# A change to a kernel

A Trainium2 kernel in raw Bass. Each change is traced through the code before it is run; then its result is given, and at the end why.

## The inputs

From the reference program:

~~~python
D_MODEL = 2048
BATCH = 1
SEQ = 256
DEPTH = 1
GRID_W = 64
CTX_LEN = 256
EPS = 1e-6
RWKV_HEADS = 16
RWKV_HEAD = 64
RWKV_DIM = RWKV_HEADS * RWKV_HEAD
DECAY_LORA = 96
AAA_LORA = 96
GATE_LORA = 256
N_DIR = 2
DECAY_SCALE = math.exp(-0.5)
LNX_EPS = 64e-5
MLA_HEADS = 16
Q_LORA = 512
KV_LORA = 512
QK_NOPE = 128
QK_ROPE = 64
V_HEAD = 128
ROPE_THETA = 10000.0
ATTN_SCALE = (QK_NOPE + QK_ROPE) ** -0.5
Q_BLOCK = 128
D_FF = 5632
CONV_W = 3
N_BRANCH = 2
RWKV_IN = 3 * RWKV_DIM + N_DIR * DECAY_LORA + N_DIR * AAA_LORA + GATE_LORA
MLA_IN = Q_LORA + KV_LORA + QK_ROPE
GATE_IN = N_BRANCH * D_MODEL
D_IN = RWKV_IN + MLA_IN + GATE_IN
RWKV_SPLITS = [RWKV_DIM, 2 * RWKV_DIM, 3 * RWKV_DIM,
               3 * RWKV_DIM + N_DIR * DECAY_LORA,
               3 * RWKV_DIM + N_DIR * (DECAY_LORA + AAA_LORA)]
DEPTH_2 = 2
D_POOL = D_MODEL // 2
D_ATTN = D_MODEL // 2
D_MIX = D_POOL + D_ATTN
POOL_WINDOWS = (2, 4, 8, 16)
N_POOL_GROUPS = len(POOL_WINDOWS)
O_POOL_V = 0
def setup_inputs(seed=0):
    out = dict(first_inputs(seed))
    for name, value in second_inputs(seed + 1).items():
        if name != "x":
            out[name + "_2"] = value
    return out
def setup_inputs(seed=0):
    import zlib
    import numpy as np
    out = dict(_drawn_inputs(seed))
    spreads = {}
    factors = {'norm_mix_pre': 4.66,
     'norm_mix_post': 8.0,
     'norm_ffn_pre': 6.715,
     'norm_ffn_post': 8.0,
     'rwkv_k_k': 46.211,
     'rwkv_k_a': 6.018,
     'rwkv_lnx_w': 38.494,
     'rwkv_lnx_b': 37.079,
     'mla_q_norm': 8.0,
     'mla_kv_norm': 8.0,
     'gate_b': 8.0,
     'ffn_conv_b': 8.0,
     'norm_w_2': 4.159,
     'pool_scale_2': 6.495,
     'q_norm_w_2': 8.0,
     'k_norm_w_2': 8.0,
     'lambda_q1_2': 3.711,
     'lambda_k1_2': 23.709,
     'lambda_k2_2': 7.969,
     'subln_w_2': 42.324}
    for name, (base, spread) in spreads.items():
        noise = np.random.default_rng([zlib.crc32(name.encode()), seed]).standard_normal(out[name].shape)
        drawn = base * np.exp(spread * noise) if base else spread * noise
        out[name] = __import__('jax').numpy.asarray(drawn.astype(out[name].dtype))
    for name, factor in factors.items():
        out[name] = (out[name] * factor).astype(out[name].dtype)
    return out
~~~

## The kernel

This version passes the check below. Parts that the changes do not touch are left out, as marked.

~~~python
from contextlib import ExitStack
import numpy as np
import concourse.bass as bass
from concourse import mybir
F32 = mybir.dt.float32
F32R = mybir.dt.float32r
ACT = mybir.ActivationFunctionType
ALU = mybir.AluOpType
AX = mybir.AxisListType
P = 128
D = 2048
DC = D // P
TOK = 256
T2 = 2 * TOK
N = 512
EPS = 1e-6
RW = 1024
LORA = 96
MLA0 = 3 * RW + 4 * LORA + 256
# ... lines 20 to 29 left out
HL = 4
LA = 3
# ... lines 32 to 38 stand in the diff
for _l in range(2):
    PHASES += [(f"poolv{_l}", 2, 16, 4, 3), (f"qkv{_l}", 2, 48, 12, 9), (f"poolg{_l}", 2, 16, 4, 3),
# ... lines 41 to 50 left out
C0, B0, D1 = _bases()
# ... lines 52 to 54 left out
RED_MID = RED_EARLY + 8 * RED_GATE + 4 * RED_WOUT
RED_ALL = RED_MID + 10 * RED_FFN
# ... lines 57 to 64 left out
VCOLS = _o
# ... lines 66 to 68 left out
COFF, _o = {}, 0
for _n, _w in CONST:
# ... lines 71 to 76 stand in the diff
    HOFF[_n] = _o
    _o += _w
# ... lines 79 to 81 left out
def constants():
# ... lines 83 to 98 left out
    put("eps", np.tile(np.array([[EPS, LNX_EPS]], np.float32), (P, 1)))
# ... lines 100 to 102 left out
    rot = np.zeros((P, P), np.float32)
# ... lines 104 to 118 left out
    first = [masks[0], masks[0].T]
# ... lines 120 to 129 left out
def head_constants():
    c = np.zeros((P, HCOLS), np.float32)
    half, row = np.arange(P) // 64, np.arange(P) % 32
    for i, n in enumerate("qk"):
        c[np.arange(P), HOFF["sum_" + n] + 2 * i + half] = 1
        c[:, HOFF["spread_" + n]:HOFF["spread_" + n] + P] = row[:, None] == 2 * i + half[None, :]
    c[:, HOFF["sum_o"]] = 1
    c[:, HOFF["spread_o"]:HOFF["spread_o"] + P] = (row == 0)[:, None]
    return c
def at(labels, label, it=0, base=0):
# ... lines 140 to 142 left out
        self.eng, self.sem, self.n, self.it, self.per, self.n0 = eng, sem, 0, 0, 0, 0
    def then(self, ins):
        ins.then_inc(self.sem, 1)
        self.n += 1
        self.eng.wait_ge(self.sem, self.it * self.per + self.n)
    def loop(self, it, per):
        self.it, self.per, self.n0 = it, per, self.n
# ... lines 150 to 152 left out
        self.it, self.per = 0, 0
def build(nc, A, out):
    ctx = ExitStack()
    with ctx:
        def sem(name):
            return ctx.enter_context(nc.semaphore(name))
        SBUF0 = 16512
        def sb(name, shape, kb, dt=F32):
            return nc.alloc_sbuf_tensor_at(name, shape, dt, offset=SBUF0 + int(kb * 1024))
        psum = ctx.enter_context(nc.psum_tensor("psum", [P, 8, 512], F32))
        PS = [psum[:, i, :] for i in range(8)]
        raw = sb("raw", [P, RAW, 2, N], 0)
        whi = sb("whi", [P, HL, N], 16, F32R)
        wlo = sb("wlo", [P, HL, N], 24, F32R)
# ... lines 167 to 173 stand in the diff
        vec = sb("vec", [P, VCOLS], 64.75)
        mod1 = sb("mod1", [P, 96, 2], 67)
        mod2 = sb("mod2", [P, 96, 2], 67.75)
        gain = sb("gain", [P, DC, 2], 68.5)
        cT = sb("cT", [P, 2, DC, 2], 68.75)
# ... lines 179 to 181 left out
        smx = sb("smx", [P, 16], 69.375)
# ... lines 183 to 193 stand in the diff
        cqlo = sb("cqlo", [P, 4, TOK], D0 + 84, F32R)
        kpe = sb("kpe", [P, T2], D0 + 88)
        oT = sb("oT", [P, 16, TOK], D0 + 90)
        ckv = sb("ckv", [P, 4, T2], D0 + 106)
        cq = sb("cq", [P, 4, TOK], D0 + 114)
        nsq1 = sb("nsq1", [P, 2, T2], D0 + 118)
        nrs1 = sb("nrs1", [P, T2], D0 + 122)
        nap1 = sb("nap1", [P, 3, T2], D0 + 124)
        ropet = sb("ropet", [P, 2, TOK], D0 + 135)
# ... lines 203 to 207 left out
        qpad = sb("qpad", [P, 2, TOK], D0 + 117)
# ... lines 209 to 277 left out
        x1 = sb("x1", [P, DC, TOK], D0 + 88)
# ... lines 279 to 281 left out
        ge = sb("ge", [P, 4, TOK], D0 + 4.25)
# ... lines 283 to 289 stand in the diff
        nrs6 = sb("nrs6", [P, T2], D0 + 74)
# ... lines 291 to 305 left out
        stmp = sb("stmp", [P, 2, T2], D0 + 96)
# ... lines 307 to 313 stand in the diff
        def H(name, rows=slice(0, P)):
            return hcon[rows, HOFF[name]:HOFF[name] + dict(HEAD_CONST)[name]]
        def V(name, i=0, n=1):
            return vec[:, VOFF[name] + i:VOFF[name] + i + n]
        def Vd(name, i, n=1):
            return vec[:, bass.ds(VOFF[name] + i, n)]
# ... lines 320 to 326 stand in the diff
        w_used = sem("w_used")
# ... lines 328 to 334 stand in the diff
        mod_ready = sem("mod_ready")
        sc_zero = sem("sc_zero")
        red_in = [sem(f"red_in{i}") for i in range(2)]
        red_done = sem("red_done")
        cond_in = sem("cond_in")
        cond_ready = sem("cond_ready")
# ... lines 341 to 348 stand in the diff
        n_f32 = sem("n_f32")
        n_hi = sem("n_hi")
        n_lo = sem("n_lo")
        dve_own = sem("dve_own")
        act_own = sem("act_own")
        mla_pe = sem("mla_pe")
# ... lines 355 to 361 stand in the diff
        MLA_ACT = ["exp0", "exp1", "exp2", "pT0", "exp3", "pT1", "pT2", "pT3"]
# ... lines 363 to 398 left out
        x1_in = sem("x1_in")
# ... lines 400 to 406 left out
        crow_in = sem("crow_in")
# ... lines 408 to 417 left out
        sg_done = sem("sg_done")
# ... lines 419 to 425 stand in the diff
        QK_HEADS = [0, 4, 1, 5, 2, 6, 3, 7]
# ... lines 427 to 447 left out
        nsq_of = [nsq0, nsq1, nsq1, nsq3, nsq3, nsq3, nsq6, nsq6]
        nrs_of = [nrs0, nrs1, nrs2, nrs3, nrs3, nrs3, nrs6, nrs6]
# ... lines 450 to 456 stand in the diff
        x2_keep = nc.dram_tensor("x2_keep", (P, DC, T2), F32, kind="Internal").ap()
        block = ctx.enter_context(nc.Block())
        @block.sync
        def _(sp):
            def seg(view, c0, lc0, nch):
                for r in range(nch // 2):
                    lc = lc0 + 2 * r
                    src = view(r)
                    c = c0 + lc
                    if not isinstance(c, int) or c >= 2 * RAW:
# ... lines 467 to 494 stand in the diff
                seg(cols(A["w_uq"], cq_, 384), C0["mla"] + it * 8, 4, 4)
            with sp.Fori(0, 4) as it:
                col = sp.snap(it * N + RW)
                seg(cols(w_in, col), C0["kv"] + it * 16, 0, 16)
            with sp.Fori(0, 2) as it:
                col = sp.snap(it * N)
# ... lines 501 to 503 left out
            with sp.Fori(0, 8) as it:
                col = sp.snap(it * N + GATE0)
                seg(cols(w_in, col), C0["gate"] + it * 16, 0, 16)
            for name, w in (("rproj", "w_rwkv_proj"), ("mproj", "w_mla_proj"), ("wout", "w_out")):
                n = 8 if name == "rproj" else 16
                with sp.Fori(0, 4) as it:
                    col = sp.snap(it * N)
# ... lines 511 to 517 left out
            with sp.Fori(0, 10) as it:
                c = C0["ffn"] + it * 48
                col, r0, r1 = sp.snap(it * N + N), sp.snap(it * N), sp.snap(it * N + 256)
# ... lines 521 to 524 left out
            for l in range(2):
                w = A["w_in_2"][l]
                def pairs(name, col0):
                    with sp.Fori(0, 2) as it:
                        col = sp.snap(it * N + col0)
                        seg(cols(w, col), C0[f"{name}{l}"] + it * 16, 0, 16)
                pairs("poolv", 0)
                with sp.Fori(0, 2) as it:
                    c = C0[f"qkv{l}"] + it * 48
                    cq_, ck, cv = sp.snap(it * N + 2048), sp.snap(it * N + 3072), sp.snap(it * N + 4096)
                    for i, col in enumerate((cq_, ck, cv)):
                        seg(cols(w, col), c, 16 * i, 16)
                pairs("poolg", 1024)
                pairs("attng", 5120)
# ... lines 539 to 553 stand in the diff
                        pool.wait_ge(red_done, 2 * m - 2)
                    pool.dma_start(red_raw[m % 2][:, :], A["w_adaT"][m // 2 * P:m // 2 * P + P, m % 2 * HALF:m % 2 * HALF + HALF]).then_inc(red_in[m % 2], 16)
            def ada_half(w, col, it, j, kh):
                c = 8 * j + kh
                if not isinstance(it, int) or it > 0 or c >= ADA_RAW:
                    pool.wait_ge(ada_used, 24 * it + c - ADA_RAW + 1 + 8 * ADA_HEAD)
# ... lines 560 to 566 stand in the diff
            pool.sem_inc(sh_free, 1)
# ... lines 568 to 650 left out
            pool.wait_ge(ada_used, 8 * (ADA_HEAD + 24))
# ... lines 652 to 654 left out
            pool.wait_ge(o_in, 16)
# ... lines 656 to 673 stand in the diff
                pool.dma_start(x2_keep, xall[:, :, :]).then_inc(x2_saved, 16)
                pool.wait_ge(x2_saved, 16 * l + 16)
                pool.wait_ge(n_lo, (3 + l) * DC + 8)
                pool.dma_start(pw[:, :, :, :], A["pool_w"][l].rearrange("g (k p) n -> p g k n", p=P)).then_inc(pw_in, 16)
                pool.wait_ge(pw_in, 16 * l + 16)
                pool.wait_ge(at_dve[l], 2 * len(AT_DVE[l]))
                pool.dma_start(xall[:, :, :], x2_keep).then_inc(x2_in, 16)
                pool.wait_ge(x2_in, 16 * l + 16)
        @block.tensor
        def _(pe):
            def ada_mm(kh, src):
                for kk in range(2):
                    for nh in range(2):
                        t = 32 * (2 * kk + nh)
                        mm = pe.matmul(PS[4][t:t + 32, 0:256], sc[:, 2 * kh + kk, :], src[:, kk, nh * 256:nh * 256 + 256],
                                       start=(kh == 0), stop=(kh == 7), tile_position=(0, t))
                mm.then_inc(ada_used, 1)
# ... lines 691 to 696 left out
            def ada_final(g, cond):
                pe.wait_ge(ada_out, g + 1)
                for m in range(4):
                    mm = pe.matmul(PS[4][:, 256 + 2 * m:258 + 2 * m], ada_sb[:, (m % 2) * P:(m % 2) * P + P],
                                   C("sel", 4 * cond + 2 * (m // 2), 4 * cond + 2 * (m // 2) + 2), start=True, stop=True)
                mm.then_inc(ada_fin, 1)
            def seg(c0, lc0, nch, b0, nblk, product, each=True, ready=None, between=None, parts=None):
                for k in range(nch):
                    slot = (lc0 + k) % HL
                    pe.wait_ge(w_lo, c0 + lc0 + k + 1)
                    if ready is not None:
                        pe.wait_ge(n_lo, ready + k + 1)
                    if parts and k % parts[1] == 0:
                        pe.wait_ge(s_lo, parts[0] + k // parts[1] + 1)
                    for m in range(nblk):
                        if k == 0 and callable(each):
                            each(m)
                        elif k == 0 and each:
                            pe.wait_ge(blk_free, b0 + m - 3)
                        pairs, dst, first = product(m, k, slot)
                        for i, (l, r) in enumerate(pairs):
                            mm = pe.matmul(dst, l, r, start=(k == 0 and i == 0 and first), stop=(k == nch - 1 and i == 2),
                                           skip_group_check=True)
                        if k == nch - 1 and m < nblk - 1:
                            mm.then_inc(blk_done, 1)
                    mm.then_inc(w_used, 1)
                    if between:
                        between(k)
            def rows(xhi, xlo, T, bank=0):
                def product(m, k, slot):
                    wh, wl = whi[:, slot, m * P:m * P + P], wlo[:, slot, m * P:m * P + P]
                    return [(wh, xhi(k)), (wh, xlo(k)), (wl, xhi(k))], PS[bank + m][:, 0:T], True
                return product
            h2 = rows(lambda k: hhi[:, :, k, :], lambda k: hlo[:, :, k, :], T2)
# ... lines 731 to 775 stand in the diff
                    return [(wh, ckvhi[:, k, :]), (wh, ckvlo[:, k, :]), (wl, ckvhi[:, k, :])], PS[m][:, :], True
                t = m - 2
                wh, wl = whi[:, slot, 256:512], wlo[:, slot, 256:512]
# ... lines 779 to 787 stand in the diff
                pe.matmul(PS[3][:, 0:TOK], rot, qraw[:, :], start=True, stop=True).then_inc(mla_pe, 1)
                def scores(u):
# ... lines 790 to 795 left out
                    pe.matmul(PS[u % 2][:, :], qpad[:, h, q0:q0 + P], kpe[:, :], start=False, stop=True).then_inc(mla_pe, 1)
                def turn(u):
# ... lines 798 to 800 left out
                    for kt in range(4):
                        tr = pe.transpose(PS[6][:, kt * P:kt * P + P], prob[:, u, kt * P:kt * P + P], ident)
# ... lines 803 to 1110 left out
            with pe.Fori(0, 10) as it:
                c, b = C0["ffn"] + it * 48, B0["ffn"] + it * 8
                seg(c, 0, 16, b, 4, f1, False, between=lambda k: k == 3 and pe.wait_ge(blk_free, b))
                down(c, 16, it, b)
                seg(c, 32, 16, b + 4, 4, f1_up, lambda m: pe.wait_ge(dn_free, it * 16 + 8 + m + 1),
# ... lines 1116 to 1128 stand in the diff
            for l in range(2):
                norm(DC, T2)
                hl = h2 if l == 0 else h1
                T = T2 if l == 0 else TOK
# ... lines 1133 to 1225 left out
                        seg(C0[f"{name}{l}"] + it * 16, 0, 16, B0[f"{name}{l}"] + it * 4, 4, hl)
# ... lines 1227 to 1239 stand in the diff
            def hi(c0, lcs, width=N):
                for lc in lcs:
                    c = c0 + lc
                    if lc % 2 == 0:
                        act.wait_ge(raw_in[(lc // 2) % RAW], 2 * c0 + 16 * (lc // 8 + 1))
                    if not isinstance(c, int) or c >= HL:
                        act.wait_ge(w_used, c - HL + 1)
                    act.activation(whi[:, lc % HL, 0:width], raw[:, (lc // 2) % RAW, lc % 2, 0:width], ACT.Copy).then_inc(w_hi, 1)
            def ada_take(g):
                act.wait_ge(ada_used, g * 8 + 8)
                act.activation(ada_sb[:, :], PS[4][:, 0:256], ACT.Copy).then_inc(ada_out, 1)
            def block_done(c_end, d0, m, nblk):
                if m < nblk - 1:
                    act.wait_ge(blk_done, d0 + m + 1)
# ... lines 1254 to 1310 stand in the diff
                d0 = D1["mla"] + it * 7
                hi(c, range(LA, 4))
                hi(c, range(4, 4 + LA), 384)
                act.wait_ge(n_lo, DC + 8)
                for m, dst in enumerate((k_sb[:, 0, :], k_sb[:, 1, :], v_sb[:, 0:2, :], v_sb[:, 2:4, :])):
                    if m == 3:
                        act.wait_ge(w_used, c + 4)
                    else:
                        act.wait_ge(blk_done, d0 + (1, 2, 4)[m])
                    act.activation(dst, PS[m][:, :], ACT.Copy).then_inc(blk_free, 1)
# ... lines 1321 to 1553 left out
            with act.Fori(0, 10) as it:
# ... lines 1555 to 1557 left out
                gelu(it + 1, c)
# ... lines 1559 to 1571 stand in the diff
                else:
                    norm(lambda k: xall[:, k, :], DC, T2, D, lambda k: act.wait_ge(blk_free, B0["out0"] + k + 1))
                split(DC, T2, nap6, lambda k: hhi[:, :, k, :], C0[f"poolv{l}"])
                T = T2 if l == 0 else TOK
# ... lines 1576 to 1660 left out
                act.wait_ge(w_used, C0[f"out{l}"])
                split_hi(mix[:, :, t0:T2], mixhi[:, :, t0:T2], lambda g: act.wait_ge(sg_done, 16 * l + 16), 2)
# ... lines 1663 to 1672 stand in the diff
            def lo(c0, lcs, width=N):
                for lc in lcs:
                    dve.wait_ge(w_hi, c0 + lc + 1)
                    dve.tensor_tensor(wlo[:, lc % HL, 0:width], raw[:, (lc // 2) % RAW, lc % 2, 0:width],
                                      whi[:, lc % HL, 0:width].bitcast(F32), ALU.subtract).then_inc(w_lo, 1)
            def reduced(n, cond, junk, acc=None):
                m, j = n // 2, n % 2
                dve.wait_ge(red_in[m % 2], 16 * (m // 2) + 16)
                if n >= 2:
                    dve.wait_ge(red_done, n - 1)
# ... lines 1683 to 1686 left out
            def ada_bias(g, mod, bias, n):
                dve.wait_ge(ada_fin, g + 1)
                dve.tensor_tensor(mod[:, bass.ds(n, 4), :], PS[4][:, 256:264].rearrange("p (m j) -> p m j", j=2),
                                  Vd(bias, n, 4).unsqueeze(2).to_broadcast([P, 4, 2]), ALU.add).then_inc(mod_ready, 1)
            nn, na = [0], [0]
            def norm_scale():
                rs = nrs_of[nn[0]]
                dve.wait_ge(n_std, nn[0] + 1)
                own.then(dve.reciprocal(rs[:, 0:nt_of[nn[0]]], rs[:, 0:nt_of[nn[0]]]))
                nn[0] += 1
                return rs
            def rest(T, buf, dst, upto_):
                while rest.n < upto_:
                    k = rest.n
                    dve.wait_ge(n_hi, k + 1)
                    d = rest.dst[k]
# ... lines 1703 to 1713 stand in the diff
                        dve.wait_ge(n_f32, i)
                    own.then(dve.tensor_tensor(buf[:, 0, 0:T], src(k), rs[:, 0:T], ALU.mult))
                    if T == T2:
                        own.then(dve.tensor_scalar(buf[:, 1 + i % 2, 0:TOK], buf[:, 0, 0:TOK], gain[:, k, 1:2], shift(k, 1), ALU.mult, ALU.add))
                        dve.tensor_scalar(buf[:, 1 + i % 2, TOK:T2], buf[:, 0, TOK:T2], gain[:, k, 0:1], shift(k, 0), ALU.mult, ALU.add).then_inc(n_f32, 1)
                    else:
                        dve.tensor_scalar(buf[:, 1 + i % 2, 0:T], buf[:, 0, 0:T], gain[:, k, 0:1], shift(k, 0), ALU.mult, ALU.add).then_inc(n_f32, 1)
                    rest.dst[i] = (lo_of(k), hi_of(k))
                    na[0] += 1
                    if after is not None and k >= 3:
# ... lines 1724 to 1730 stand in the diff
                    if i - rest.n >= 2:
                        rest(T, buf, None, i - 1)
                    if i >= 2:
                        dve.wait_ge(n_lo, i - 1)
                    dve.scalar_tensor_tensor(buf[:, 1 + i % 2, 0:T], src(k), g(k), rs[:, 0:T], ALU.mult, ALU.mult).then_inc(n_f32, 1)
# ... lines 1736 to 1739 left out
            dve.wait_ge(const_in, 48)
# ... lines 1741 to 1771 stand in the diff
                lo(c, range(LA, 4))
                lo(c, range(4, 4 + LA), 384)
                lo(c, range(4 + LA, 8), 384)
                lo(c, range(8, 8 + LA))
                dve.wait_ge(mla_pe, at(MLA_PE, "rot", it))
# ... lines 1777 to 1779 left out
                dve.tensor_tensor(qpad[64:P, 1, :], ropet[64:P, 0, :], ropet[64:P, 1, :], ALU.add).then_inc(mla_dve, 1)
# ... lines 1781 to 2168 left out
            for l in range(2):
# ... lines 2170 to 2173 left out
                T = T2 if l == 0 else TOK
# ... lines 2175 to 2296 left out
def layout(x):
# ... lines 2298 to 2302 left out
    vec = [fm(x["b_ada"][0]), fm(x["norm_mix_pre"][0]), fm(x["norm_mix_post"][0]), fm(x["norm_ffn_pre"][0]),
# ... lines 2304 to 2309 left out
    vec = np.ascontiguousarray(np.concatenate(vec, 1))
# ... lines 2311 to 2313 left out
    pvec = np.stack([fm(v).T for v in pair], 2)
    pvec = np.concatenate([pvec, np.zeros_like(pvec[:1])], 0)
    pvec2 = np.stack([fm(v).T for v in (x["rwkv_lnx_w"][0], x["rwkv_lnx_b"][0])], 2)
# ... lines 2317 to 2322 stand in the diff
    uq = x["mla_w_uq"][0].reshape(512, 8, 2, 192)
    uq = np.concatenate([uq[..., :128].reshape(512, 8, 256), uq[..., 128:].reshape(512, 8, 128)], 2).reshape(512, 8 * 384)
    ukv = x["mla_w_ukv"][0].reshape(512, 8, 2, 2, 128).transpose(0, 1, 3, 2, 4).reshape(512, 8 * 512)
# ... lines 2326 to 2332 stand in the diff
            "w_gate": x["ffn_w_gate"][0], "w_val": x["ffn_w_val"][0], "w_down": x["ffn_w_down"][0],
            "w_ada_2": np.ascontiguousarray(w_ada_2[:, :8 * N]), "w_adaT": np.ascontiguousarray(w_ada_2[:, 8 * N:].T), "cond": cond, "w_in_2": x["w_in_2"], "pool_w": x["pool_w_2"], "w_out_2": x["w_out_2"]}
def kernel(**inputs):
    import concourse.bacc as bacc
    from concourse.bass_utils import run_bass_kernel_spmd
# ... lines 2338 to 2344 stand in the diff
~~~

## The check

Each version is built for the chip and then run in the instruction-level simulator with its race detector on. The run must end, and the outputs must be finite and agree with the reference within bounds. A version can fail by a data race, a semaphore race, a deadlock, NaN or inf, wrong values, a read of memory that it has not written, or a refusal by the build. The simulator fills memory that was never written with NaN and refuses most reads of bytes that still belong to an earlier tile.

## Change 1, to the kernel above

~~~diff
--- before.py
+++ after.py
@@ -32,7 +32,7 @@
 ADA_RAW = 3
 ADA_HEAD = 8
 HALF = D // 2
-PHASES = [("ckv", 1, 16, 4, 3), ("cq", 1, 16, 4, 3), ("kpe", 1, 16, 1, 0), ("mla", 8, 8, 7, 7),
+PHASES = [("ckv", 1, 16, 4, 3), ("kpe", 1, 16, 1, 0), ("cq", 1, 16, 4, 3), ("mla", 8, 8, 7, 7),
           ("kv", 4, 16, 4, 3), ("r", 2, 16, 4, 3), ("lora", 1, 16, 4, 3), ("gl", 1, 16, 2, 1),
           ("rwkv", 8, 0, 0, 0), ("gate", 8, 16, 4, 3), ("rproj", 4, 8, 4, 3), ("mproj", 4, 16, 4, 3),
           ("wout", 4, 16, 4, 3), ("ffn0", 1, 32, 8, 6), ("ffn", 10, 48, 8, 18), ("ffn1", 1, 16, 0, 12)]
@@ -71,6 +71,7 @@
     COFF[_n] = _o
     _o += _w
 CCOLS = _o
+CFIRST = COFF["rot"]
 HEAD_CONST = [("sum_q", 32), ("sum_k", 32), ("sum_o", 32), ("spread_q", 128), ("spread_k", 128), ("spread_o", 128)]
 HOFF, _o = {}, 0
 for _n, _w in HEAD_CONST:
@@ -167,7 +168,7 @@
         ada_raw = [sb(f"ada_raw{i}", [P, 2, N], kb) for i, kb in enumerate((32, 36, 60.5))]
         red_raw = [sb(f"red_raw{i}", [P, HALF], 32 + 4 * i) for i in range(2)]
         red_sum = sb("red_sum", [P, 2, 2], 64.5)
-        ada_head = sb("ada_head", [P, 2, 8, 2, N], 70)
+        ada_head = sb("ada_head", [P, 8, 2, N], 70 + 64)
         ada_sb = sb("ada_sb", [P, 256], 40)
         sc = sb("sc", [P, DC, 32], 43)
         con = sb("con", [P, CCOLS], 45)
@@ -183,11 +184,10 @@
         D0 = 70
         hhi = sb("hhi", [P, 2, DC, TOK], D0 + 0, F32R)
         hlo = sb("hlo", [P, 2, DC, TOK], D0 + 32, F32R)
-        xrow = sb("xrow", [P, 4, D], D0 + 64)
         xT = sb("xT", [P, DC, T2], D0 + 96)
         nsq0 = sb("nsq0", [P, 2, T2], D0 + 128)
         nrs0 = sb("nrs0", [P, T2], D0 + 132)
-        nap0 = sb("nap0", [P, 3, T2], D0 + 64)
+        nap0 = sb("nap0", [P, 3, T2], 32)
         ckvhi = sb("ckvhi", [P, 4, T2], D0 + 64, F32R)
         ckvlo = sb("ckvlo", [P, 4, T2], D0 + 72, F32R)
         cqhi = sb("cqhi", [P, 4, TOK], D0 + 80, F32R)
@@ -283,7 +283,6 @@
         uhi = sb("uhi", [P, 4, TOK], D0 + 32, F32R)
         ulo = sb("ulo", [P, 4, TOK], D0 + 36, F32R)
         yffn = sb("yffn", [P, DC, TOK], D0 + 64)
-        crow = sb("crow", [P, 2, D], D0 + 0)
         xall = sb("xall", [P, DC, T2], D0 + 104)
         nap6 = sb("nap6", [P, 3, T2], D0 + 64)
         nsq6 = sb("nsq6", [P, 2, T2], D0 + 84)
@@ -307,7 +306,6 @@
         pw = sb("pw", [P, 4, 2, 256], D0 + 120)
         xp = sb("xp", [P, 2, 2, TOK + 32], D0 + 128)
         sw = sb("sw", [P, 2, 2, TOK + 32], D0 + 132.5)
-        orow = sb("orow", [P, 2, D], D0 + 0)
         def C(name, a=0, b=None):
             w = dict(CONST)[name]
             return con[:, COFF[name] + a:COFF[name] + (w if b is None else b)]
@@ -320,7 +318,7 @@
         ident, ones, bones, bmean, rot = C("ident"), C("ones"), C("bones"), C("bmean"), C("rot")
         cos, sin = C("cos"), C("sin")
         const_in = sem("const_in")
-        rows_in = sem("rows_in")
+        xT_in = [sem(f"xT_in{i}") for i in range(4)]
         raw_in = [sem(f"raw_in{i}") for i in range(RAW)]
         w_hi = sem("w_hi")
         w_lo = sem("w_lo")
@@ -328,7 +326,7 @@
         blk_done = sem("blk_done")
         blk_free = sem("blk_free")
         ada_in = [sem(f"ada_in{i}") for i in range(ADA_RAW)]
-        ada_hin = [sem(f"ada_hin{i}") for i in range(2)]
+        ada_hin = [sem(f"ada_hin{i}") for i in range(8)]
         ada_used = sem("ada_used")
         ada_out = sem("ada_out")
         ada_fin = sem("ada_fin")
@@ -341,8 +339,6 @@
         cond_st = sem("cond_st")
         cond_in2 = sem("cond_in2")
         sc_ready = sem("sc_ready")
-        tr_done = sem("tr_done")
-        tr_out = sem("tr_out")
         n_sq = sem("n_sq")
         n_mm = sem("n_mm")
         n_std = sem("n_std")
@@ -355,7 +351,6 @@
         mla_act = sem("mla_act")
         mla_dve = sem("mla_dve")
         rope_mm = sem("rope_mm")
-        x_saved = sem("x_saved")
         w_in = A["w_in"]
         MLA_PE = ["rot", "S0", "S1", "S2", "S3", "T0", "T1", "PV0", "T2", "T3", "PV1"]
         MLA_DVE = ["q", "nmx0", "nmx1", "pn0", "nmx2", "pn1", "nmx3", "pn2", "pn3", "o0", "o1"]
@@ -419,7 +414,7 @@
         at_pe = [sem(f"at_pe{l}") for l in range(2)]
         at_act = [sem(f"at_act{l}") for l in range(2)]
         at_dve = [sem(f"at_dve{l}") for l in range(2)]
-        fin_tr, fin_cp, out_st = sem("fin_tr"), sem("fin_cp"), sem("out_st")
+        out_st = sem("out_st")
         TILES = [[0, 1, 2, 3], [2, 3]]
         UNITS = [[(h, t) for h in range(4) for t in TILES[l]] for l in range(2)]
         last_of = lambda l, u: UNITS[l][u][1] == 3
@@ -450,7 +445,6 @@
         nt_of = [T2, T2, TOK, TOK, TOK, TOK, T2, T2]
         def like(buf, dst):
             return buf.rearrange("p (s t) -> p s t", t=TOK) if len(dst.shape) == 3 else buf
-        x_keep = nc.dram_tensor("x_keep", (P, DC, TOK), F32, kind="Internal").ap()
         rkv = nc.dram_tensor("rkv", (24, P, T2), F32, kind="Internal").ap()
         o_keep = nc.dram_tensor("o_keep", (P, 16, TOK), F32, kind="Internal").ap()
         cond_keep = nc.dram_tensor("cond_keep", (P, 2, D), F32, kind="Internal").ap()
@@ -467,28 +461,26 @@
                         sp.wait_ge(w_lo, c - 2 * RAW + 2)
                     slot = (lc // 2) % RAW
                     sp.dma_start(raw[:, slot, :, 0:src.shape[2]], src).then_inc(raw_in[slot], 16)
-            def cols(w, col, n=N):
-                return lambda r: w[256 * r:256 * r + 256, bass.ds(col, n)].rearrange("(a p) n -> p a n", p=P)
-            sp.dma_start(con[:, :], A["consts"]).then_inc(const_in, 16)
+            def cols(w, col, n=N, r0=0):
+                return lambda r: w[256 * (r + r0):256 * (r + r0) + 256, bass.ds(col, n)].rearrange("(a p) n -> p a n", p=P)
+            sp.dma_start(cT[:, :, :, :], A["cT"]).then_inc(const_in, 16)
             sp.dma_start(vec[:, :], A["vec"]).then_inc(const_in, 16)
-            sp.dma_start(cT[:, :, :, :], A["cT"]).then_inc(const_in, 16)
-            for t in range(2):
-                sp.dma_start(xrow[:, t, :], A["ctx"][P * t:P * t + P, :]).then_inc(rows_in, 16)
-                sp.dma_start(xrow[:, 2 + t, :], A["x"][P * t:P * t + P, :]).then_inc(rows_in, 16)
-            def ada_group(p, col, it=None):
+            sp.dma_start(con[:, 0:CFIRST], A["consts"][:, 0:CFIRST]).then_inc(const_in, 16)
+            def ada_group(g):
+                col = (g + 4) % ADA_HEAD * N
                 for kh in range(8):
-                    if it is not None:
-                        sp.wait_ge(ada_used, it * 16 + 8 * p - 15 + kh)
-                    sp.dma_start(ada_head[:, p, kh, :, :], A["w_ada"][256 * kh:256 * kh + 256, bass.ds(col, N)].rearrange("(a p) n -> p a n", p=P)).then_inc(ada_hin[p], 16)
-            for p in range(2):
-                ada_group(p, p * N)
-            with sp.Fori(1, ADA_HEAD // 2) as it:
-                c0, c1 = sp.snap(it * 2 * N), sp.snap(it * 2 * N + N)
-                ada_group(0, c0, it)
-                ada_group(1, c1, it)
-            seg(cols(w_in, MLA0 + 512), C0["ckv"], 0, 16)
+                    n = 8 * g + kh
+                    if n >= 8:
+                        sp.wait_ge(ada_used, n - 7)
+                    sp.dma_start(ada_head[:, kh, :, :], A["w_ada"][256 * kh:256 * kh + 256, col:col + N].rearrange("(a p) n -> p a n", p=P)).then_inc(ada_hin[kh], 16)
+            for g in range(5):
+                ada_group(g)
+            for r0, r1, g in ((0, 4, 5), (4, 6, 6), (6, 8, 7)):
+                seg(cols(w_in, MLA0 + 512, N, r0), C0["ckv"], 2 * r0, 2 * (r1 - r0))
+                ada_group(g)
+            sp.dma_start(con[:, CFIRST:CCOLS], A["consts"][:, CFIRST:CCOLS]).then_inc(const_in, 16)
+            seg(cols(A["w_kpe"], 0, P), C0["kpe"], 0, 16)
             seg(cols(w_in, MLA0), C0["cq"], 0, 16)
-            seg(cols(A["w_kpe"], 0, P), C0["kpe"], 0, 16)
             with sp.Fori(0, 8) as it:
                 cu, cq_ = sp.snap(it * N), sp.snap(it * 384)
                 seg(cols(A["w_ukv"], cu), C0["mla"] + it * 8, 0, 4)
@@ -539,15 +531,14 @@
                 with sp.Fori(0, 4) as it:
                     col = sp.snap(it * N)
                     seg(cols(A["w_out_2"][l], col), C0[f"out{l}"] + it * 16, 0, 16)
-            for t in range(2):
-                sp.wait_ge(fin_cp, 32)
-                sp.dma_start(out[P * t:P * t + P, :], orow[:, t, :]).then_inc(out_st, 16)
-            sp.wait_ge(out_st, 32)
+            for k0, k1 in ((0, 4), (4, 8), (8, 12), (12, 13), (13, 14), (14, 15), (15, 16)):
+                sp.wait_ge(blk_free, B0["out1"] + k1)
+                sp.dma_start(out[:, k0:k1, :], xall[:, k0:k1, TOK:T2]).then_inc(out_st, 16)
+            sp.wait_ge(out_st, 7 * 16)
         @block.gpsimd
         def _(pool):
-            pool.wait_ge(tr_out, DC)
-            pool.dma_start(x_keep, xT[:, :, TOK:T2]).then_inc(x_saved, 16)
-            pool.wait_ge(x_saved, 16)
+            for i in range(4):
+                pool.dma_start(xT[:, 4 * i:4 * i + 4, :], A["xT"][:, 4 * i:4 * i + 4, :]).then_inc(xT_in[i], 16)
             def reduce_in(n0, n1):
                 for m in range(n0 // 2, n1 // 2):
                     if m >= 2:
@@ -560,7 +551,6 @@
                 if not isinstance(it, int):
                     pool.sem_inc(pool_gate, 1)
                 pool.dma_start(ada_raw[c % ADA_RAW][:, :, :], A[w][256 * kh:256 * kh + 256, bass.ds(col, N)].rearrange("(a p) n -> p a n", p=P)).then_inc(ada_in[c % ADA_RAW], 16)
-            pool.wait_ge(ada_fin, ADA_HEAD)
             pool.wait_ge(mla_dve, 8 * len(MLA_DVE))
             pool.dma_start(o_keep, oT[:, :, :]).then_inc(o_saved, 16)
             pool.dma_start(cond_e[:, :, :], A["cond"]).then_inc(cond_in, 16)
@@ -656,18 +646,17 @@
             reduce_in(RED_EARLY + 4, RED_EARLY + 8 * RED_GATE + 4)
             pool.wait_ge(cond_in2, 16)
             pool.wait_ge(s_lo, 2 + 4)
-            pool.dma_start(x1[:, :, :], x_keep).then_inc(x1_in, 16)
+            pool.dma_start(x1[:, :, :], A["xT"][:, :, TOK:T2]).then_inc(x1_in, 16)
             pool.wait_ge(x1_in, 16)
             reduce_in(RED_EARLY + 8 * RED_GATE + 4, RED_ALL)
             pool.wait_ge(u_lo, 44)
-            for t in range(2):
-                pool.dma_start(crow[:, t, :], A["ctx_2"][P * t:P * t + P, :]).then_inc(crow_in, 16)
+            pool.wait_ge(red_done, RED_ALL)
+            pool.dma_start(xall[:, :, 0:TOK], A["ctx_2T"]).then_inc(crow_in, 16)
             pool.dma_start(hcon[:, :], A["hconsts"]).then_inc(hcon_in, 16)
             pool.wait_ge(hcon_in, 16)
-            pool.wait_ge(crow_in, 32)
+            pool.wait_ge(crow_in, 16)
             for l in range(2):
                 if l == 0:
-                    pool.wait_ge(tr_out, 2 * DC)
                     pool.wait_ge(x1_done, 2 * DC)
                 else:
                     pool.wait_ge(blk_free, B0["poolv1"])
@@ -731,45 +720,51 @@
             h1 = rows(lambda k: hhi[:, 1, k, :], lambda k: hlo[:, 1, k, :], TOK)
             nq = [0]
             nn = [0]
+            def norm_step(k, n, T):
+                pe.wait_ge(n_sq, nq[0] + 1)
+                if k == 0 and nn[0] > 0:
+                    pe.wait_ge(n_std, nn[0])
+                pe.matmul(PS[5][:, 0:T], ones, nsq_of[nn[0]][:, nq[0] % 2, 0:T], start=(k == 0),
+                          stop=(k == n - 1)).then_inc(n_mm, 1)
+                nq[0] += 1
+                nn[0] += k == n - 1
             def norm(n, T):
                 for k in range(n):
-                    pe.wait_ge(n_sq, nq[0] + 1)
-                    if k == 0 and nn[0] > 0:
-                        pe.wait_ge(n_std, nn[0])
-                    pe.matmul(PS[5][:, 0:T], ones, nsq_of[nn[0]][:, nq[0] % 2, 0:T], start=(k == 0),
-                              stop=(k == n - 1)).then_inc(n_mm, 1)
-                    nq[0] += 1
-                nn[0] += 1
+                    norm_step(k, n, T)
+            def head_group(g):
+                if g:
+                    pe.wait_ge(mod_ready, g)
+                for kh in range(8):
+                    pe.wait_ge(ada_hin[kh], 16 * g + 16)
+                    ada_mm(kh, ada_head[:, kh, :, :])
+            def head_final(g):
+                ada_final(g, 0)
             pe.wait_ge(const_in, 48)
-            pe.wait_ge(rows_in, 64)
-            for d in range(DC):
-                if d >= 2:
-                    pe.wait_ge(tr_out, d - 1)
-                for t in range(4):
-                    tr = pe.transpose(PS[6 + d % 2][:, t * P:t * P + P], xrow[:, t, d * P:d * P + P], ident)
-                tr.then_inc(tr_done, 1)
+            pe.wait_ge(sc_ready, 2)
+            head_group(0)
             norm(DC, T2)
-            pe.wait_ge(sc_ready, 2)
-            with pe.Fori(0, ADA_HEAD // 2) as it:
-                for p in range(2):
-                    g = it * 2 + p
-                    pe.wait_ge(ada_hin[p], it * 128 + 128)
-                    if p == 1:
-                        pe.wait_ge(mod_ready, g)
-                    for kh in range(8):
-                        ada_mm(kh, ada_head[:, p, kh, :, :])
-                    ada_final(g, 0)
-                pe.wait_ge(mod_ready, it * 2 + 2)
-            seg(C0["ckv"], 0, 16, 0, 4, h2, each=False, ready=0)
-            pe.wait_ge(blk_free, B0["cq"])
-            seg(C0["cq"], 0, 16, 0, 4, h1, each=False)
+            head_final(0)
+            for g in range(1, 5):
+                head_group(g)
+                head_final(g)
+            def shifts(k):
+                if k % 4 == 0 and k < 12:
+                    head_group(5 + k // 4)
+                if k % 4 == 1 and k < 12:
+                    head_final(5 + k // 4)
+            def key_steps(k):
+                if k == 2:
+                    pe.wait_ge(const_in, 64)
+                    pe.wait_ge(blk_free, B0["kpe"] + 1)
+                    pe.matmul(PS[6][:, 0:TOK], rot, kpe[:, TOK:T2], start=True, stop=True).then_inc(rope_mm, 1)
+                if 3 <= k < 7:
+                    norm_step(k - 3, 4, T2)
+            seg(C0["ckv"], 0, 16, 0, 4, h2, each=False, ready=0, between=shifts)
+            pe.wait_ge(mod_ready, ADA_HEAD)
+            seg(C0["kpe"], 0, 16, 0, 1, rows(lambda k: hhi[:, :, k, :], lambda k: hlo[:, :, k, :], T2, 4), each=False)
             pe.wait_ge(blk_free, B0["kpe"])
-            seg(C0["kpe"], 0, 16, 0, 1, h2, each=False)
-            norm(4, T2)
-            norm(4, TOK)
-            pe.wait_ge(blk_free, B0["mla"])
-            pe.matmul(PS[6][:, 0:TOK], rot, kpe[:, TOK:T2], start=True, stop=True).then_inc(rope_mm, 1)
-            pe.wait_ge(n_lo, DC + 8)
+            seg(C0["cq"], 0, 16, 0, 4, h1, each=False, between=key_steps)
+            pe.wait_ge(n_lo, DC + 4)
             def ukv(m, k, slot):
                 if m < 2:
                     wh, wl = whi[:, slot, m * P:m * P + P], wlo[:, slot, m * P:m * P + P]
@@ -779,9 +774,11 @@
                 xh, xl = ckvhi[:, k, t * P:t * P + P], ckvlo[:, k, t * P:t * P + P]
                 return [(xh, wh), (xh, wl), (xl, wh)], PS[2 + t // 2][:, (t % 2) * 256:(t % 2) * 256 + 256], t % 2 == 0
             uq = rows(lambda k: cqhi[:, k, :], lambda k: cqlo[:, k, :], TOK)
-            with pe.Fori(0, 8) as it:
+            for it in range(8):
                 pe.wait_ge(blk_free, B0["mla"] + it * 7)
-                seg(C0["mla"] + it * 8, 0, 4, 0, 6, ukv, each=False)
+                seg(C0["mla"] + it * 8, 0, 4, 0, 6, ukv, each=False, between=lambda k: it == 0 and k == 0 and norm(4, TOK))
+                if it == 0:
+                    pe.wait_ge(n_lo, DC + 8)
                 pe.wait_ge(blk_free, B0["mla"] + it * 7 + 4)
                 seg(C0["mla"] + it * 8, 4, 4, 0, 3, uq, each=False)
                 pe.wait_ge(blk_free, B0["mla"] + it * 7 + 7)
@@ -1116,13 +1113,6 @@
                     between=lambda k: k == 3 and pe.wait_ge(dn_free, it * 16 + 16))
             down(C0["ffn1"], 0, 10)
             pe.wait_ge(dn_free, 160 + 12)
-            pe.wait_ge(crow_in, 32)
-            for d in range(DC):
-                if d >= 2:
-                    pe.wait_ge(tr_out, DC + d - 1)
-                for t in range(2):
-                    tr = pe.transpose(PS[6 + d % 2][:, t * P:t * P + P], crow[:, t, d * P:d * P + P], ident)
-                tr.then_inc(tr_done, 1)
             norm(DC, TOK)
             pe.wait_ge(lam_pr, 1)
             pe.matmul(PS[7][:, 256:260], ones, lam[:, 0:4], start=True, stop=True).then_inc(lam_mm, 1)
@@ -1227,13 +1217,6 @@
                 xm = rows(lambda k: mixhi[:, k, t0:T2], lambda k: mixlo[:, k, t0:T2], T)
                 with pe.Fori(0, 4) as it:
                     seg(C0[f"out{l}"] + it * 16, 0, 16, B0[f"out{l}"] + it * 4, 4, xm, parts=(10 + 8 * l, 2))
-            pe.wait_ge(blk_free, B0["out1"] + 16)
-            for d in range(DC):
-                for t in range(2):
-                    i = 2 * d + t
-                    if i >= 2:
-                        pe.wait_ge(fin_cp, i - 1)
-                    pe.transpose(PS[6 + t][:, 0:P], xall[:, d, TOK + t * P:TOK + t * P + P], ident).then_inc(fin_tr, 1)
         @block.scalar
         def _(act):
             own = Own(act, act_own)
@@ -1254,57 +1237,62 @@
                 else:
                     act.wait_ge(w_used, c_end)
             nq, nn, na = [0], [0], [0]
+            def square(src, T, ready=None):
+                if ready:
+                    ready()
+                if nq[0] >= 2:
+                    act.wait_ge(n_mm, nq[0] - 1)
+                act.activation(nsq_of[nn[0]][:, nq[0] % 2, 0:T], src, ACT.Square).then_inc(n_sq, 1)
+                nq[0] += 1
+            def root(T, width):
+                act.wait_ge(n_mm, nq[0])
+                act.activation(nrs_of[nn[0]][:, 0:T], PS[5][:, 0:T], ACT.Sqrt, bias=C("eps", 0, 1), scale=1.0 / width).then_inc(n_std, 1)
+                nn[0] += 1
             def norm(src, n, T, width, ready=None):
-                sq, rs = nsq_of[nn[0]], nrs_of[nn[0]]
                 for k in range(n):
-                    if ready:
-                        ready(k)
-                    if nq[0] >= 2:
-                        act.wait_ge(n_mm, nq[0] - 1)
-                    act.activation(sq[:, nq[0] % 2, 0:T], src(k), ACT.Square).then_inc(n_sq, 1)
-                    nq[0] += 1
-                act.wait_ge(n_mm, nq[0])
-                act.activation(rs[:, 0:T], PS[5][:, 0:T], ACT.Sqrt, bias=C("eps", 0, 1), scale=1.0 / width).then_inc(n_std, 1)
-                nn[0] += 1
-            def split(n, T, buf, dst, after=None):
+                    square(src(k), T, ready and (lambda: ready(k)))
+                root(T, width)
+            def split(n, T, buf, dst, after=None, width=N, then=None):
                 for k in range(n):
                     act.wait_ge(n_f32, na[0] + 1)
                     act.activation(dst(k), like(buf[:, 1 + na[0] % 2, 0:T], dst(k)), ACT.Copy).then_inc(n_hi, 1)
                     na[0] += 1
                     if after is not None and k >= 2:
-                        hi(after, [LA + k - 2])
+                        hi(after, [LA + k - 2], width if LA + k - 2 >= 16 else N)
+                    if then:
+                        then(k)
             act.wait_ge(const_in, 48)
             act.wait_ge(sc_zero, 1)
             for j in range(2):
                 act.activation(sc[:, :, 2 * j:2 * j + 2], cT[:, j, :, :], ACT.Silu).then_inc(sc_ready, 1)
-            for d in range(DC):
-                act.wait_ge(tr_done, d + 1)
-                act.activation(xT[:, d, :], PS[6 + d % 2][:, :], ACT.Copy).then_inc(tr_out, 1)
-            norm(lambda k: xT[:, k, :], DC, T2, D, lambda k: act.wait_ge(tr_out, k + 1))
-            with act.Fori(0, ADA_HEAD) as it:
-                ada_take(it)
+            norm(lambda k: xT[:, k, :], DC, T2, D, lambda k: act.wait_ge(xT_in[k // 4], 16))
+            for g in range(5):
+                ada_take(g)
             hi(0, range(LA))
             c = C0["ckv"]
-            split(DC, T2, nap0, lambda k: hhi[:, :, k, :], c)
-            hi(c, range(LA + 14, 16 + LA))
-            act.wait_ge(x_saved, 16)
+            split(DC, T2, nap0, lambda k: hhi[:, :, k, :], c, P, lambda k: k % 4 == 2 and k < 12 and ada_take(5 + k // 4))
+            hi(c, range(LA + 14, 16 + LA), P)
             for m in range(4):
                 block_done(c + 16, D1["ckv"], m, 4)
                 act.activation(ckv[:, m, :], PS[m][:, :], ACT.Copy).then_inc(blk_free, 1)
+            c = C0["kpe"]
+            hi(c, range(LA, 16), P)
+            hi(c, range(16, 16 + LA))
+            act.wait_ge(w_used, c + 16)
+            act.activation(kpe[:, :], PS[4][:, :], ACT.Copy).then_inc(blk_free, 1)
             c = C0["cq"]
-            hi(c, range(LA, 16))
-            hi(c, range(16, 16 + LA), P)
+            for i in range(LA, 16):
+                hi(c, (i,))
+                if 3 <= i < 7:
+                    square(ckv[:, i - 3, :], T2, lambda: act.wait_ge(blk_free, B0["ckv"] + i - 2))
+                if i == 10:
+                    root(T2, 512)
+            hi(c, range(16, 16 + LA))
+            split(4, T2, nap1, lambda k: ckvhi[:, k, :])
             for m in range(4):
                 block_done(c + 16, D1["cq"], m, 4)
                 act.activation(cq[:, m, :], PS[m][:, 0:TOK], ACT.Copy).then_inc(blk_free, 1)
-            c = C0["kpe"]
-            hi(c, range(LA, 16), P)
-            hi(c, range(16, 16 + LA))
-            norm(lambda k: ckv[:, k, :], 4, T2, 512, lambda k: act.wait_ge(blk_free, B0["ckv"] + k + 1))
-            act.wait_ge(w_used, c + 16)
-            act.activation(kpe[:, :], PS[0][:, :], ACT.Copy).then_inc(blk_free, 1)
             norm(lambda k: cq[:, k, :], 4, TOK, 512, lambda k: act.wait_ge(blk_free, B0["cq"] + k + 1))
-            split(4, T2, nap1, lambda k: ckvhi[:, k, :])
             split(4, TOK, nap1, lambda k: cqhi[:, k, :])
             with act.Fori(0, 8) as it:
                 c = C0["mla"] + it * 8
@@ -1559,13 +1547,10 @@
                 hi(c, range(28 + LA, 48 + LA))
                 u_split(B0["ffn"] + it * 8 + 4)
             hi(C0["ffn1"], range(LA, 16 + LA))
-            for d in range(DC):
-                act.wait_ge(tr_done, DC + d + 1)
-                act.activation(xall[:, d, 0:TOK], PS[6 + d % 2][:, 0:TOK], ACT.Copy).then_inc(tr_out, 1)
             norm(lambda k: yffn[:, k, :], DC, TOK, D, lambda k: act.wait_ge(dn_free, 160 + k + 1))
             act.wait_ge(lam_mm, 1)
             act.activation(lam[:, 0:4], PS[7][:, 256:260], ACT.Exp).then_inc(lam_e, 1)
-            act.wait_ge(tr_out, 2 * DC)
+            act.wait_ge(crow_in, 16)
             for l in range(2):
                 if l == 0:
                     norm(lambda k: xall[:, k, :], DC, T2, D, lambda k: act.wait_ge(x1_done, DC + k + 1))
@@ -1663,10 +1648,6 @@
                 with act.Fori(0, 4 if l == 0 else 3) as it:
                     hi(C0[f"out{l}"] + it * 16, range(LA, 16 + LA))
             hi(C0["out1"] + 48, range(LA, 16))
-            for d in range(DC):
-                for t in range(2):
-                    act.wait_ge(fin_tr, 2 * d + t + 1)
-                    act.activation(orow[:, t, d * P:d * P + P], PS[6 + t][:, 0:P], ACT.Copy).then_inc(fin_cp, 1)
         @block.vector
         def _(dve):
             own = Own(dve, dve_own)
@@ -1703,11 +1684,13 @@
                     dve.tensor_tensor(d[0], like(buf[:, 1 + k % 2, 0:T], d[0]), d[1].bitcast(F32), ALU.subtract).then_inc(n_lo, 1)
                     rest.n += 1
             rest.n, rest.dst = 0, {}
-            def modulated(n, T, src, buf, rs, shift, hi_of, lo_of, after=None):
+            def modulated(n, T, src, buf, rs, shift, hi_of, lo_of, after=None, width=N, first=None):
                 for k in range(n):
                     i = na[0]
                     if i - rest.n >= 2:
                         rest(T, buf, None, i - 1)
+                    if first:
+                        first(k)
                     if i >= 2:
                         dve.wait_ge(n_lo, i - 1)
                     if i >= 1:
@@ -1724,7 +1707,7 @@
                         lo(after, [LA + k - 3])
                 rest(T, buf, None, na[0])
                 if after is not None:
-                    lo(after, [LA + n - 3])
+                    lo(after, [LA + n - 3], width if LA + n - 3 >= 16 else N)
             def gained(n, T, src, buf, rs, g, hi_of, lo_of):
                 for k in range(n):
                     i = na[0]
@@ -1741,31 +1724,38 @@
             dve.tensor_scalar(mu_keep[:, :], V("mu", 0, 30), -1.0, 1.0, ALU.mult, ALU.add)
             dve.tensor_scalar(mu_half[:, :], V("mu", 0, 30), 0.5, None, ALU.mult)
             rs = norm_scale()
-            with dve.Fori(0, ADA_HEAD) as it:
-                ada_bias(it, mod1, "b_ada", it * 4)
-            dve.wait_ge(mod_ready, ADA_HEAD)
+            for g in range(4):
+                ada_bias(g, mod1, "b_ada", 16 + 4 * g)
+            dve.wait_ge(mod_ready, 4)
             own.then(dve.scalar_tensor_tensor(gain[:, :, :], mod1[:, 16:32, :], 1.0, V("mix_pre", 0, 16).unsqueeze(2).to_broadcast([P, 16, 2]),
                                               ALU.add, ALU.mult))
             c = C0["ckv"]
-            lo(0, range(LA))
+            def shift_in(k):
+                if k % 4 == 0:
+                    ada_bias(4 + k // 4, mod1, "b_ada", k)
+                    dve.wait_ge(mod_ready, 5 + k // 4)
+                if k == 0:
+                    lo(c, range(LA))
             modulated(DC, T2, lambda k: xT[:, k, :], nap0, rs, lambda k, j: mod1[:, k, j:j + 1],
-                      lambda k: hhi[:, :, k, :], lambda k: hlo[:, :, k, :], c)
-            lo(c, range(LA + 14, 16 + LA))
-            c = C0["cq"]
-            lo(c, range(LA, 16))
-            lo(c, range(16, 16 + LA), P)
+                      lambda k: hhi[:, :, k, :], lambda k: hlo[:, :, k, :], c, P, shift_in)
+            lo(c, range(LA + 14, 16 + LA), P)
             c = C0["kpe"]
             lo(c, range(LA, 16), P)
             lo(c, range(16, 16 + LA))
-            rs = norm_scale()
+            c = C0["cq"]
+            for i in range(LA, 16):
+                lo(c, (i,))
+                if i == 6:
+                    dve.wait_ge(rope_mm, 1)
+                    dve.tensor_tensor(ropet[:, 0, :], kpe[:, TOK:T2], cos, ALU.mult)
+                    own.then(dve.tensor_tensor(ropet[:, 1, :], PS[6][:, 0:TOK], sin, ALU.mult))
+                    own.then(dve.tensor_tensor(kpe[:, TOK:T2], ropet[:, 0, :], ropet[:, 1, :], ALU.add))
+                if i == 11:
+                    rs = norm_scale()
             gained(4, T2, lambda k: ckv[:, k, :], nap1, rs, lambda k: V("kv_norm", k), lambda k: ckvhi[:, k, :], lambda k: ckvlo[:, k, :])
+            lo(c, range(16, 16 + LA))
             rs = norm_scale()
             gained(4, TOK, lambda k: cq[:, k, :], nap1, rs, lambda k: V("q_norm", k), lambda k: cqhi[:, k, :], lambda k: cqlo[:, k, :])
-            dve.wait_ge(rope_mm, 1)
-            dve.tensor_tensor(ropet[:, 0, :], kpe[:, TOK:T2], cos, ALU.mult)
-            own.then(dve.tensor_tensor(ropet[:, 1, :], PS[6][:, 0:TOK], sin, ALU.mult))
-            own.then(dve.tensor_tensor(kpe[:, TOK:T2], ropet[:, 0, :], ropet[:, 1, :], ALU.add))
-            own.then(dve.memset(qpad[:, :, :], 0.0))
             with dve.Fori(0, 8) as it:
                 own.loop(it, 9)
                 c = C0["mla"] + it * 8
@@ -2317,6 +2307,8 @@
     pvec2 = np.concatenate([np.zeros_like(pvec2[:1]), pvec2], 0)
     def two(a, b):
         return np.stack([a.reshape(DC, P).T, b.reshape(DC, P).T], 2)
+    def feature_major(a):
+        return np.ascontiguousarray(a.T.reshape(DC, P, -1).transpose(1, 0, 2))
     cT = np.ascontiguousarray(np.stack([two(x["c"], x["c_ctx"]), two(x["c_2"], x["c_ctx_2"])], 1))
     cond = np.tile(np.stack([x["c_2"].reshape(D), x["c_ctx_2"].reshape(D)])[None], (P, 1, 1))
     w_ada_2 = np.concatenate(list(x["w_ada_2"]), 1)
@@ -2326,7 +2318,7 @@
     w_in = x["w_in"][0]
     kpe = w_in[:, MLA0 + 1024:MLA0 + 1088]
     lora = lambda w: np.concatenate([w[0].transpose(1, 0, 2), np.zeros((LORA, 2, P), np.float32)], 2)
-    return {"consts": constants(), "hconsts": head_constants(), "vec": vec, "pvec": pvec, "pvec2": pvec2, "cT": cT, "x": x["x"][0], "ctx": x["ctx"][0], "ctx_2": x["ctx_2"][0],
+    return {"consts": constants(), "hconsts": head_constants(), "vec": vec, "pvec": pvec, "pvec2": pvec2, "cT": cT, "xT": feature_major(np.concatenate([x["ctx"][0], x["x"][0]], 0)), "ctx_2T": feature_major(x["ctx_2"][0]),
             "w_ada": x["w_ada"][0], "w_in": w_in, "w_kpe": np.ascontiguousarray(np.concatenate([kpe, kpe], 1)),
             "w_uq": np.ascontiguousarray(uq), "w_ukv": np.ascontiguousarray(ukv), "w2": lora(x["rwkv_w2"]), "a2": lora(x["rwkv_a2"]),
             "g2": x["rwkv_g2"][0], "w_rwkv_proj": x["w_rwkv_proj"][0], "w_mla_proj": x["w_mla_proj"][0], "w_out": x["w_out"][0],
@@ -2338,7 +2330,7 @@
     arrays = layout({k: np.asarray(v) for k, v in inputs.items()})
     nc = bacc.Bacc("TRN2", target_bir_lowering=False, num_devices=1)
     A = {k: nc.dram_tensor(f"in_{k}", a.shape, F32, kind="ExternalInput").ap() for k, a in arrays.items()}
-    out = nc.dram_tensor("out", (TOK, D), F32, kind="ExternalOutput").ap()
+    out = nc.dram_tensor("out", (P, DC, TOK), F32, kind="ExternalOutput").ap()
     build(nc, A, out)
     r = run_bass_kernel_spmd(nc, [{f"in_{k}": a for k, a in arrays.items()}], core_ids=[0])
-    return r.results[0]["out"].reshape(1, TOK, D)
+    return np.ascontiguousarray(r.results[0]["out"].reshape(P, DC, TOK).transpose(2, 1, 0)).reshape(1, TOK, D)
~~~

### Trace

1. The diff in order.
- `PHASES`: kpe goes before cq. `CFIRST` splits `con` into two loads.
- `ada_head` becomes 8 slots (32 KiB) at 134. `xrow`, `crow`, `orow` go; `nap0` moves to 32.
- Semaphores: `xT_in[4]` and `ada_hin[8]` are added; `rows_in`, `tr_done`, `tr_out`, `x_saved`, `fin_tr`, `fin_cp` go.
- SP: three loads, streamed adaLN groups interleaved with ckv, kpe before cq, output straight from `xall`.
- Pool: loads `xT`, x1 and `ctx_2T` feature-major, and adds a wait on `red_done`.
- PE: transposes go; head groups and norm steps run between matmul chunks; kpe uses PS[4]; the mla loop is unrolled.
- ACT: square and root are split out, `ada_take` sits inside `split`, kpe comes before cq.
- DVE: scale groups first, shift groups inside `modulated`, rope moved into the cq pass, and `own.then(dve.memset(qpad[:, :, :], 0.0))` removed.
- Host layout transposes input and output.

2. Loads. `const_in` reaches 48 after cT, vec and the first part of con. Can the fourth load meet a wait for 48? It is issued after SP waits for `ada_used` and `w_lo`, which need PE, ACT and DVE past their waits for 48. PE waits for 64 before using `rot`, and DVE uses cos and sin after `rope_mm`. The table order before `rot` is left out, so membership of eps, ones and sel is not decided here.

3. Head groups. SP load n waits for `ada_used` n-7: n=8 waits 1, n=39 waits 32. PE waits `ada_hin[kh]` at 16g+16. Group g loads column block (g+4)%8; g=0 gives 4, matching bias index 16, and g=4 gives block 0, matching k=0. Group 1 overwrites PS[4] only after `mod_ready` 1, which follows the take and the bias. Each wait names one increment.

4. Could the interleaving in ckv deadlock? At k=0, PE needs w_lo 1 and n_lo 1, then runs group 5 after `mod_ready` 5, given at DVE k=0. ACT takes group 5 after its step k=2, which needs only DVE's k=2. PE finalises at k=1. DVE at k=4 first runs `rest(T, buf, None, i - 1)`, giving n_lo 3, then waits `ada_fin` 6. Enough.
For the middle group, DVE k=8 has given n_lo 7 and w_lo 8; PE needs n_lo 6 at k=5, and ACT takes group 6 at k=6. SP's group 6 follows c=10, needing w_lo 4. For the last group, DVE k=12 has given n_lo 11, and PE finalises at k=9 needing n_lo 10; SP's c=14 needs w_lo 8. No cycle.

5. kpe and cq. PE waits `mod_ready` 8 before kpe writes PS[4], so the bias reads are over. cq waits `B0["kpe"]`, so PS[0..3] are copied out. ACT's square at i=5 needs n_mm 17, given by PE at cq k=3, which needs w_lo 4; ACT has already issued hi 3. The square at i=6 needs PE k=4 and w_lo 5. The root at i=10 needs PE k=6. DVE at i=6 waits `rope_mm`, issued at PE k=2 after ACT's kpe copy. These close.
In mla iteration 0, PE reaches `norm(4, TOK)` after chunk 0, whose lo DVE issued before the second `norm_scale`. Then n_lo DC+8 is awaited before uq. This closes too.

6. Moved memory. `nap0` covers 32 to 38 KiB; Pool's later users of that space sit behind `mla_dve`. `ada_head` covers D0+64 to D0+96; ckvhi and kpe are written there after ckv's PE work. ckv overwrites xT only after `blk_done` or w_used from ckv's last chunk, which PE runs after n_lo 16, and that implies all of xT was consumed. The output DMA waits `B0["out1"] + k1`, the same per-chunk form that the layer norm uses against out0 for reading `xall`. The other FFN buffers under `xall` are left out.

7. The removed memset: who now writes the rest of `qpad`? It is [P,2,256] float32, 2 KiB, at D0+117 to D0+119. The loop's visible write is `qpad[64:P, 1, :]`, the upper half for head 1. The reader is `pe.matmul(PS[u % 2][:, :], qpad[:, h, q0:q0 + P], kpe[:, :], start=False, stop=True)`, over all 128 partitions. `w_kpe` is `[kpe, kpe]`, so both halves of kpe hold the key. The layout therefore relies on the other half of each head's slice being zero. No added line zeroes it, under that name or in that address range. Three neighbouring DVE lines are left out, but they are unchanged and lie between the rot wait and the head-1 write.

8. What bytes are there instead? cq covers D0+114 to D0+118 with 1 KiB per k, so `cq[:, 3, :]` is exactly `qpad[:, 0, :]`. nsq1 starts at D0+118. The cq norm begins at nq=20, even, so its third square (nq=22) is the last in slot 0, width TOK: `qpad[:, 1, :]` holds cq[2] squared. These bytes are written and finite, so a NaN from unwritten memory is not indicated. Head 0's scores gain a sum over 64 rows of cq times kpe, and head 1's a sum of squares times kpe.

9. Is this access ordered? The cq and square writes precede DVE's norm scale and gained pass, and the score matmul follows `mla_dve`. The stale bytes are read in order, so no race is visible. The stale half persists through all eight iterations, affecting every head pair. Softmax then weights the keys differently, and oT carries it into the output.

10. Weighing. The reordered waits close, with some regions under left-out lines. The lost zero padding of `qpad` is met on every schedule, on finite bytes ordered by semaphores. The forecast is finite attention output that differs from the reference; a refusal over bytes written under another name is the lesser possibility.

Verdict before the run: it gives wrong values (chance of passing: 6 in 100).

### Result

The version read memory that it had not written, or went out of bounds.

~~~text
RuntimeError: Attempt to read data for sbuf tensor qpad_94 (id: 51) accessed memory that's potentially conflicting with
  - cq_84 (line 162, 
~~~

## Trying a fix

Steps 7 and 8 found it: the unwritten halves of `qpad` (`qpad_94`) hold bytes of `cq` (`cq_84`), and the simulator refuses the read; the message is cut after "line 162,". The repair must zero `qpad` after the last reads of `cq` and `nsq1`, before the loop.

~~~diff
--- before.py
+++ after.py
@@ -1757,4 +1757,5 @@
             rs = norm_scale()
             gained(4, TOK, lambda k: cq[:, k, :], nap1, rs, lambda k: V("q_norm", k), lambda k: cqhi[:, k, :], lambda k: cqlo[:, k, :])
+            own.then(dve.memset(qpad[:, :, :], 0.0))
             with dve.Fori(0, 8) as it:
                 own.loop(it, 9)
~~~

The memset follows the second `gained` pass, the last reader of `cq`; `n_std` already orders the squares and PE's reads of `nsq1` before it. `own.then` waits for completion, and `own.loop` takes the raised count as its base. Every score matmul comes after `mla_dve`, so it finds zeros or rope values. The remaining risk is a second fault in the reordered phases or under left-out buffers, which the refusal hid; the traced waits close, so a pass is likely. Chance of passing: 88 in 100.

The patched version passed the check.

The run confirms that restoring the zeros is enough for the check; the patched version was not run on a chip. It cures the fault and gives up only the deletion of the memset. The cause says the unwritten halves "hold bytes of `cq`": true of `qpad[:, 0, :]` alone, since `qpad[:, 1, :]` lies over `nsq1`. "Every score matmul comes after `mla_dve`" rests on left-out lines, a guess there.

## Why change 1 failed

The check's description gives the deciding rule: most reads of bytes that still belong to an earlier tile are refused. Before the change, the memset after the last reads of `cq` and `nsq1` made all of `qpad` its own before any score read it. That the reading instruction is the score matmul is likely; the message does not name it. By the code's arithmetic a chip would be harmed too: stale values times the duplicated `kpe` rows enter the scores. Not run.

The trace in hindsight. Steps 7 and 8 found the deleted line, the reader and the overlap. Step 8's remark that "a NaN from unwritten memory is not indicated" holds, since the bytes were written. The outcome was misjudged in step 10, which forecast finite output that differs and called a refusal "the lesser possibility". It took finite bytes written under another name to be readable up to the comparison. The refusal stops the run at the read, before any output is compared, so wrong values could not come first.

The patched version passes with the reordered phases unchanged, which agrees with steps 4 and 5, where the waits close, and with step 9, which saw no race.

To carry over. When a change removes a memset of a buffer that shares an address with earlier tensors, list which partitions later writes leave untouched and whose bytes they hold; if a read reaches them, this checker in most cases refuses the read before wrong values can be compared.
